# A change to a kernel

A Trainium2 kernel in raw Bass. Each change is traced through the code before it is run; then its result is given, and at the end why.

## The inputs

From the reference program:

~~~python
D_MODEL = 1024
BATCH = 1
SEQ = 256
DEPTH = 2
BLOCK = 128
EPS = 1e-6
ROPE_BASE = 10000.0
MLA_HEADS = 8
MLA_NOPE = 64
MLA_ROPE = 32
MLA_V = 64
MLA_Q_RANK = 384
MLA_KV_RANK = 256
RET_HEADS = 8
RET_DK = 64
RET_DV = 128
SWA_HEADS = 16
SWA_KV_HEADS = 2
SWA_DIM = 64
WINDOW = 128
SB_HEADS = 8
SB_DIM = 64
D_FF = 3584
N_EXPERTS = 8
TOP_K = 2
MOE_BLOCK = 256
AB_SPLITS = (MLA_Q_RANK, MLA_KV_RANK, MLA_ROPE, RET_HEADS * RET_DK, RET_HEADS * RET_DK, RET_HEADS * RET_DV, RET_HEADS * RET_DV)
AB_IN = sum(AB_SPLITS)
AB_MIX = MLA_HEADS * MLA_V + RET_HEADS * RET_DV
CD_SPLITS = (SWA_HEADS * SWA_DIM, SWA_KV_HEADS * SWA_DIM, SWA_KV_HEADS * SWA_DIM, SB_HEADS * SB_DIM, SB_HEADS * SB_DIM, SB_HEADS * SB_DIM)
CD_IN = sum(CD_SPLITS)
CD_MIX = SWA_HEADS * SWA_DIM + SB_HEADS * SB_DIM
kernel_name = "hybrid_mla_retention_swa_stickbreak_moe"
_drawn_inputs = setup_inputs
def setup_inputs(seed: int = 0) -> dict:
    key = jax.random.key(seed)
    ks = iter(jax.random.split(key, 32))
    NE = (DEPTH + 1) // 2
    NO = DEPTH // 2
    def w(shape, fan_in):
        return jax.random.normal(next(ks), shape, jnp.float32) * (fan_in ** -0.5)
    def gain(shape):
        return 1.0 + 0.02 * jax.random.normal(next(ks), shape, jnp.float32)
    return {
        'x': jax.random.normal(next(ks), (BATCH, SEQ, D_MODEL), jnp.float32),
        'ab_norm': gain((NE, D_MODEL)),
        'ab_w_in': w((NE, D_MODEL, AB_IN), D_MODEL),
        'mla_q_norm': gain((NE, MLA_Q_RANK)),
        'mla_w_uq': w((NE, MLA_Q_RANK, MLA_HEADS * (MLA_NOPE + MLA_ROPE)), MLA_Q_RANK),
        'mla_kv_norm': gain((NE, MLA_KV_RANK)),
        'mla_w_ukv': w((NE, MLA_KV_RANK, MLA_HEADS * (MLA_NOPE + MLA_V)), MLA_KV_RANK),
        'ret_gn': gain((NE, RET_HEADS * RET_DV)),
        'ab_w_out': w((NE, AB_MIX, D_MODEL), AB_MIX),
        'ffn_norm': gain((NE, D_MODEL)),
        'ffn_w_gate': w((NE, D_MODEL, D_FF), D_MODEL),
        'ffn_w_up': w((NE, D_MODEL, D_FF), D_MODEL),
        'ffn_w_down': w((NE, D_FF, D_MODEL), D_FF),
        'cd_norm': gain((NO, D_MODEL)),
        'cd_w_in': w((NO, D_MODEL, CD_IN), D_MODEL),
        'swa_sinks': 0.5 * jax.random.normal(next(ks), (NO, SWA_HEADS), jnp.float32),
        'cd_w_out': w((NO, CD_MIX, D_MODEL), CD_MIX),
        'moe_norm': gain((NO, D_MODEL)),
        'moe_router': w((NO, D_MODEL, N_EXPERTS), D_MODEL),
        'moe_w_gate': w((NO, N_EXPERTS, D_MODEL, D_FF), D_MODEL),
        'moe_w_up': w((NO, N_EXPERTS, D_MODEL, D_FF), D_MODEL),
        'moe_w_down': w((NO, N_EXPERTS, D_FF, D_MODEL), D_FF),
        'final_norm': gain((D_MODEL,)),
    }
def setup_inputs(seed=0):
    import zlib
    import numpy as np
    out = dict(_drawn_inputs(seed))
    spreads = {}
    factors = {'mla_q_norm': 8.0,
     'mla_kv_norm': 3.275,
     'ret_gn': 3.955,
     'cd_norm': 3.147,
     'swa_sinks': 26.665,
     'final_norm': 7.989,
     'ffn_norm': 3.0,
     'moe_norm': 4.513}
    for name, (base, spread) in spreads.items():
        noise = np.random.default_rng([zlib.crc32(name.encode()), seed]).standard_normal(out[name].shape)
        drawn = base * np.exp(spread * noise) if base else spread * noise
        out[name] = __import__('jax').numpy.asarray(drawn.astype(out[name].dtype))
    for name, factor in factors.items():
        out[name] = (out[name] * factor).astype(out[name].dtype)
    return out
~~~

## The kernel

This version passes the check below. Parts that the changes do not touch are left out, as marked.

~~~python
from contextlib import ExitStack
import concourse.bass as bass
from concourse import mybir
F32 = mybir.dt.float32
F32R = mybir.dt.float32r
I32 = mybir.dt.int32
U32 = mybir.dt.uint32
ALU = mybir.AluOpType
ACT = mybir.ActivationFunctionType
AX = mybir.AxisListType.X
P = 128
TB = 2
# ... lines 13 to 28 left out
FC = 512
NFC = FF // FC
NE = 8
CAP = 128
PLACES = 96
PARTS = 3
AB_UNITS = 32
UNIT = 1024
NBUF = 4
# ... lines 38 to 42 left out
U_CD_IN = U_FFN + 12 * NFC
# ... lines 44 to 52 left out
CONST_WIDTHS = dict(
    ident=128, g_ab=8, eps=8, incl=128, negones=128, ones=128, before=128, strict=128, iota=328, cos_m=64, sin_m=64,
# ... lines 55 to 62 left out
def trunk(nc, x, consts, decay_t, ab_w_in, w_uq, w_ukv, ab_w_out, f_gate, f_up, f_down,
          cd_w_in, cd_w_out, router, m_gate, m_up, m_down, moe_gain, final_gain, out):
    with ExitStack() as ctx:
# ... lines 66 to 68 left out
        H_AT, XN_AT, XT_AT, SPLIT_AT = 0, 8192, 16384, 32768
# ... lines 70 to 72 left out
        ARENA = CONST_OFF + (CONST_BYTES + 63) // 64 * 64 + 1024
# ... lines 74 to 82 left out
        w_hi = place("w_hi", [P, NBUF, UNIT], F32R, at=SPLIT_AT)
        w_lo = place("w_lo", [P, NBUF, UNIT], F32R, at=SPLIT_AT + 16384)
# ... lines 85 to 89 left out
        def const(name, a=0, b=None):
            o = CONST_AT[name]
            return cst[:, o + a:o + (CONST_WIDTHS[name] if b is None else b)]
# ... lines 93 to 146 left out
        eh = [place(f"eh{i}", [PLACES, FC], at=ARENA + 2048 * i) for i in range(2)]
        hT_hi = [place(f"hT_hi{i}", [P, 4, PLACES], F32R, at=(ARENA + 4096, XT_AT + 4096)[i]) for i in range(2)]
        hT_lo = [place(f"hT_lo{i}", [P, 4, PLACES], F32R, at=(ARENA + 6144, XT_AT + 6144)[i]) for i in range(2)]
        squares = place("squares", [P, D], at=XT_AT)
        g_moe_row = place("g_moe_row", [P, D], at=XT_AT + 12288)
        y_hi = place("y_hi", [PLACES, D], F32R, at=ARENA + 8192)
        y_rows = place("y_rows", [PLACES, D], at=ARENA + 8192)
        xe_rows = place("xe_rows", [P, D], at=XT_AT + 12288)
        y_lo = place("y_lo", [PLACES, D], F32R, at=XT_AT + 12288)
# ... lines 156 to 159 left out
        row_to = place("row_to", [PLACES, 1], U32, at=ARENA + 13504)
        gate_next = place("gate_next", [P, 1], at=ARENA + 13536)
        place_gate = place("place_gate", [PLACES, 1], at=ARENA + 13568)
# ... lines 163 to 165 left out
        pickT = place("pickT", [PLACES, TB, P], F32R, at=ARENA + 14336)
# ... lines 167 to 174 left out
        pb = [ctx.enter_context(nc.psum_tensor(f"bank{i}", [P, 512], F32))[:, :] for i in range(8)]
        def sem(name):
            return ctx.enter_context(nc.semaphore(name))
# ... lines 178 to 223 left out
        gather_banked, gather_hi, gathered, pgt_banked, e_silu, e_prod, h_banked, hT_done, hT_lo_done, y_done, \
            sc_banked, sc_done = (
                sem("e_" + n) for n in ("gather_banked", "gather_hi", "gathered", "pgt_banked", "silu", "prod",
                                        "h_banked", "hT", "hT_lo", "y", "sc_banked", "sc_done"))
# ... lines 228 to 239 left out
        def bc(ap, n, at=1):
# ... lines 241 to 243 left out
        def mm3(out_, a_hi, a_lo, b_hi, b_lo, first, last, **kw):
            nc.tensor.matmul(out_, a_hi, b_hi, start=first, stop=False, **kw)
            nc.tensor.matmul(out_, a_hi, b_lo, start=False, stop=False, **kw)
            return nc.tensor.matmul(out_, a_lo, b_hi, start=False, stop=last, **kw)
        def hi_unit(act, src, buf, width, full, unit):
            act.wait_ge(*full)
            act.wait_ge(unit_used, unit + 1)
            nc.scalar.activation(w_hi[:, buf, 0:width], src, ACT.Copy).then_inc(hi_ready, 1)
        def lo_unit(dve, src, buf, width, unit):
            dve.wait_ge(hi_ready, unit + 1)
            nc.vector.tensor_tensor(w_lo[:, buf, 0:width], src, f32(w_hi[:, buf, 0:width]),
# ... lines 255 to 266 left out
        def turned_act(act, use, gain, dst, ks=range(KD)):
# ... lines 268 to 271 left out
        def turned_dve(dve, use, gain, ks=range(KD)):
# ... lines 273 to 279 left out
        def norm_pe(pe, use, ks=range(KD)):
            for k in ks:
# ... lines 282 to 286 left out
                for tb in range(TB):
                    ins = nc.tensor.transpose(norm_bank(use, k)[:, tb * P:tb * P + P],
                                              h[:, tb, k * P:k * P + P], const("ident"))
# ... lines 290 to 293 left out
        def pair_out(bank, v, a):
            for first in (True, False):
                cols, src = (slice(0, 256), slice(0, 256)) if first else (slice(P, 256), slice(256, 384))
                for r in range(2):
                    ins = nc.tensor.matmul(pb[bank][half_rows(r), cols], v[r][0 if first else 1], a[r][:, src],
                                           start=first, stop=not first, skip_group_check=True)
# ... lines 300 to 457 left out
        def l0_dve(dve):
# ... lines 459 to 468 left out
            def rope(x_, cos, sin, half, a, b, out_, heads=None):
                vs(nc.vector.tensor_tensor(a, x_, cos, ALU.mult))
                vs(nc.vector.tensor_tensor(b[:, :, 0:half], x_[:, :, half:2 * half], sin[:, :, 0:half], ALU.mult))
                vs(nc.vector.tensor_tensor(b[:, :, half:2 * half], x_[:, :, 0:half], sin[:, :, half:2 * half],
# ... lines 473 to 608 left out
        def l0_pe(pe):
            def project(d):
# ... lines 611 to 617 left out
                for kk in range(2):
                    k = 2 * u + kk
                    for tb in range(TB):
                        t, wk = slice(tb * P, tb * P + P), slice(kk * w, kk * w + w)
                        ins = mm3(pb[2 * (c % 2) + tb][:, 0:w], xT_hi[:, k, t], xT_lo[:, k, t],
                                  w_hi[:, u, wk], w_lo[:, u, wk], k == 0, k == KD - 1)
                ins.then_inc(unit_used, 1)
            def output_half(k, n):
# ... lines 626 to 629 left out
                for tb in range(TB):
                    t, w = slice(tb * P, tb * P + P), slice(n * 512, n * 512 + 512)
                    ins = mm3(pb[2 * n + tb], a_hi[:, t], a_lo[:, t], w_hi[:, k % NBUF, w], w_lo[:, k % NBUF, w],
# ... lines 633 to 637 left out
            def output(d):
# ... lines 639 to 642 left out
                for n in range(2):
                    if k == 0:
                        pe.wait_ge(ab_evac, 7 + n)
                    for tb in range(TB):
                        t, w = slice(tb * P, tb * P + P), slice(n * 512, n * 512 + 512)
                        ins = mm3(pb[2 * n + tb], a_hi[:, t], a_lo[:, t], w_hi[:, k % NBUF, w], w_lo[:, k % NBUF, w],
                                  k == 0, k == KM - 1)
                ins.then_inc(unit_used, 1)
            def turn_latent(src, blocks, banks, part):
                pe.wait_ge(ab_evac, part + 1)
                for b in range(blocks):
                    for tb in range(TB):
                        ins = nc.tensor.transpose(
                            pb[banks[b // 2]][:, (b % 2) * 256 + tb * P:(b % 2) * 256 + tb * P + P],
                            src[:, tb, b * P:b * P + P], const("ident"))
# ... lines 658 to 676 left out
            def turn_heads(src, part, banked):
                for i in range(4 * part, 4 * part + 4):
                    for tb in range(TB):
                        c0 = (i % 2) * 256 + tb * P
                        ins = nc.tensor.transpose(pb[qk_banks(part)[i % 4 // 2]][0:MLA_D, c0:c0 + P],
                                                  src[:, tb, i * MLA_D:i * MLA_D + MLA_D], const("ident"))
                ins.then_inc(banked, 1)
            def turn_ret(r):
# ... lines 685 to 687 left out
                for kk in range(2):
                    b = 2 * r + kk
                    for tb in range(TB):
                        ins = nc.tensor.transpose(pb[RT_BANK][:, kk * 256 + tb * P:kk * 256 + tb * P + P],
                                                  rqk[:, tb, b * P:b * P + P], const("ident"))
# ... lines 693 to 699 left out
            def turn(i):
                pe.wait_ge(mla_p, i + 1)
                if i:
                    pe.wait_ge(pT_done, i)
                for b in range(3):
                    ins = nc.tensor.transpose(pb[MLA_PT][:, b * P:b * P + P], p_sb[i % 2][:, b * P:b * P + P],
                                              const("ident"))
                ins.then_inc(pT_banked, 1)
# ... lines 708 to 735 left out
            def turn_mix(g):
                pe.wait_ge(mix_done, g + 1)
                for k in range(4 * g, 4 * g + 4):
                    for tb in range(TB):
                        c0 = (k % 2) * 256 + tb * P
                        ins = nc.tensor.transpose(pb[4 + k // 2][:, c0:c0 + P], mix[:, tb, k * P:k * P + P],
                                                  const("ident"))
                ins.then_inc(mixT_banked, 1)
            for d in range(L0_UNITS):
# ... lines 745 to 775 left out
                if mla_at(d, 1) is not None:
                    if d == 17:
                        pe.wait_ge(qT_done, 2)
                    turn(mla_at(d, 1))
# ... lines 780 to 987 left out
                    nc.vector.tensor_tensor(v, v, bc(const("before"), 2), ALU.mult).then_inc(sp_done, 1)
# ... lines 989 to 1042 left out
        def l1_pe(pe):
            def project(d):
# ... lines 1045 to 1048 left out
                buf = (U_CD_IN + d) % NBUF
# ... lines 1050 to 1057 left out
                for kk, k in enumerate(ks):
# ... lines 1059 to 1062 left out
                    for tb in range(TB):
                        t, wk = slice(tb * P, tb * P + P), slice(kk * w, kk * w + w)
                        ins = mm3(pb[2 * (c % 2) + tb][:, 0:w], xT_hi[:, k, t], xT_lo[:, k, t],
                                  w_hi[:, buf, wk], w_lo[:, buf, wk], k == 0, k == KD - 1)
                ins.then_inc(unit_used, 1)
            def output(d):
                n, kp = OUT1_ORDER[d - CD_UNITS]
                buf = (U_CD_IN + d) % NBUF
# ... lines 1071 to 1078 left out
                for i in range(4):
# ... lines 1080 to 1083 left out
                    ins = mm3(pb[OUT1_BANKS[n][tb]], mixT1_hi[:, k, t], mixT1_lo(k)[:, t],
                              w_hi[:, buf, wk], w_lo[:, buf, wk], k == 0, k == KM - 1)
# ... lines 1086 to 1088 left out
            def turn_in(r):
                for kk in range(2):
                    b = T_BLOCKS[r] + kk
                    for tb in range(TB):
# ... lines 1093 to 1098 left out
                        ins = nc.tensor.transpose(pb[T_BANKS[r]][:, kk * 256 + tb * P:kk * 256 + tb * P + P], src,
                                                  const("ident"))
# ... lines 1101 to 1110 left out
            def turn(i):
                pe.wait_ge(p_done, i + 1)
                if i:
                    pe.wait_ge(pT_done, MLA_H + i)
                for b in range(3):
                    ins = nc.tensor.transpose(pt_bank(i)[:, b * P:b * P + P],
                                              p_sb1[i % 2][:, 1 + b * P:1 + b * P + P], const("ident"))
                ins.then_inc(pT_banked, 1)
# ... lines 1119 to 1124 left out
            def z_scores(j):
                if j:
                    pe.wait_ge(t_done, j)
                for part in range(2):
                    for i in (j, j + 1):
                        r, z = half_rows(i), pb[Z_BANKS[i % 2]]
                        q, k = cT[r, 10 + i // 2, :], cT[r, 14 + i // 2, :]
                        if part == 0:
                            nc.tensor.matmul(z[:, 0:256], k[:, 0:P], q[:, 0:256], start=True, stop=False,
                                             skip_group_check=True)
                        else:
                            ins = nc.tensor.matmul(z[:, 256:384], k[:, P:256], q[:, P:256], start=False, stop=False,
                                                   skip_group_check=True)
                ins.then_inc(z_banked, 2)
            def log_after(j):
                pe.wait_ge(sp_done, j + 1)
                z, sp_ = pb[Z_BANKS[j % 2]], sb_sp[j % 3]
                nc.tensor.matmul(z[:, 0:256], const("incl"), sp_[:, 0:256], start=False, stop=False,
                                 skip_group_check=True)
                nc.tensor.matmul(z[:, P:256], const("negones"), sp_[:, 256:384], start=False, stop=False,
                                 skip_group_check=True)
                nc.tensor.matmul(z[:, 256:384], const("incl"), sp_[:, 256:384], start=False, stop=True,
                                 skip_group_check=True).then_inc(acc_banked, 1)
# ... lines 1148 to 1155 left out
            for d in range(L1_UNITS):
# ... lines 1157 to 1192 left out
                if swa_at(d, 1) is not None:
                    if d == 8:
                        pe.wait_ge(cT_act, 1)
                    turn(swa_at(d, 1))
# ... lines 1197 to 1226 left out
        def f_hi(act, kind, c, first, units=range(4)):
            for u in units:
# ... lines 1229 to 1236 left out
                nc.scalar.activation(f_split(w_hi, u), f_block(kind, u), ACT.Copy).then_inc(hi_ready, 1)
        def f_lo(dve, kind, first, units=range(4)):
            for u in units:
# ... lines 1240 to 1243 left out
                nc.vector.tensor_tensor(f_split(w_lo, u), f_block(kind, u), f32(f_split(w_hi, u)),
                                        ALU.subtract).then_inc(split_ready, 1)
        def f_gate_first(pe):
            def products(j, ks):
                pe.wait_ge(split_ready, U_FFN + j + 1)
                for k in ks:
                    pe.wait_ge(xT_done, KD + k + 1)
                    w = slice(k * P, k * P + P)
                    nc.tensor.matmul(pb[j], w_hi[:, j, w], xT_both[:, :, k, :], start=k == 0, stop=False,
                                     skip_group_check=True)
                    ins = nc.tensor.matmul(pb[j][:, 0:256], w_lo[:, j, w], xT_hi[:, k, :], start=False,
                                           stop=k == KD - 1, skip_group_check=True)
# ... lines 1256 to 1264 left out
        def f_gate_up(pe, kind, c, first):
            for j in range(4):
# ... lines 1267 to 1271 left out
                for k in range(KD):
                    w = slice(k * P, k * P + P)
                    nc.tensor.matmul(pb[j], w_hi[:, j, w], xT_both[:, :, k, :], start=k == 0, stop=False,
                                     skip_group_check=True)
                    ins = nc.tensor.matmul(pb[j][:, 0:256], w_lo[:, j, w], xT_hi[:, k, :], start=False,
                                           stop=k == KD - 1, skip_group_check=True)
                ins.then_inc(unit_used, 1)
        G_LAST = U_FFN + 8 + 12 * (NFC - 2)
        def f_down_pe(pe, first, start, stop, fT_hi=fT_hi, fT_lo=fT_lo):
            for t in range(4):
                pe.wait_ge(split_ready, first + t + 1)
                for tb in range(TB):
                    for n in range(2):
                        w, tk = slice(n * 512, n * 512 + 512), slice(tb * P, tb * P + P)
                        ins = mm3(pb[4 + 2 * tb + n], fT_hi[:, t, tk], fT_lo[:, t, tk], w_hi[:, t, w],
                                  w_lo[:, t, w], start and t == 0, stop and t == 3, skip_group_check=True)
                ins.then_inc(unit_used, 1)
        def f_down_last(pe, first):
            for n in range(2):
                for t in range(4):
                    if n == 0:
                        pe.wait_ge(split_ready, first + t + 1)
                    for tb in range(TB):
                        w, tk = slice(n * 512, n * 512 + 512), slice(tb * P, tb * P + P)
                        ins = mm3(pb[4 + 2 * tb + n], fT_last_hi[:, t, tk], fT_last_lo[:, t, tk], w_hi[:, t, w],
                                  w_lo[:, t, w], False, t == 3, skip_group_check=True)
# ... lines 1298 to 1363 left out
        def f_diag_dve(dve):
            inverse_rms(dve, 1)
            dve.wait_ge(rstd_done, 2)
            for tb in range(TB):
                nc.vector.tensor_scalar(f_diag[:, tb, :], const("ident"), rstd[:, tb:tb + 1], None,
# ... lines 1369 to 1493 left out
        def m_hi(act, item, q, units=slice(0, 4)):
            for m, u, n, buf in m_units(item)[units]:
                hi_unit(act, m_src(m, u), buf, UNIT, m_loaded(m, q), UPE * q + (U_MOE + n))
        def m_lo(dve, item, q, units=slice(0, 4)):
            for m, u, n, buf in m_units(item)[units]:
                lo_unit(dve, m_src(m, u), buf, UNIT, UPE * q + (U_MOE + n))
        LAST = NFC - 1
# ... lines 1501 to 1516 left out
        def turn_rows(pe, r):
            for kk in range(4):
                k = 4 * r + kk
                ins = nc.tensor.transpose(pb[2 + r][:, kk * P:kk * P + P], xe_rows[:, k * P:k * P + P],
                                          const("ident"))
# ... lines 1522 to 1524 left out
        def prepare_pick(dve, e, part):
            for tb in range(TB):
                nc.vector.tensor_scalar(pick[:, tb, :], const("iota", PLACES * part + 1, PLACES * part + CAP + 1),
# ... lines 1528 to 1570 left out
        def moe_act(act, part):
            def silu_(c, q):
                act.wait_ge(*m_used("g", c, q))
                act.wait_ge(h_banked, 7 * q + max(c, 1))
                nc.scalar.activation(eh[c % 2], pb[2 * (c % 2)][0:PLACES], ACT.Silu).then_inc(e_silu, 1)
            def turned(c, q):
                act.wait_ge(h_banked, 7 * q + (c + 2))
# ... lines 1578 to 1581 left out
                nc.scalar.activation(hT_hi[c % 2].rearrange("p j t -> p (j t)"), pb[6][:, 0:4 * PLACES], ACT.Copy).then_inc(hT_done, 1)
            def outputs(q, last):
                act.wait_ge(row_ready, q + 1)
                for n in range(2):
                    if last and n == 0:
                        act.wait_ge(y_left, part + 1)
                    else:
                        act.wait_ge(*m_used("d", LAST, q))
                    dst = y_hi if last else y_rows
                    nc.scalar.activation(dst[:, n * 512:n * 512 + 512], pb[4 + n][0:PLACES], ACT.Copy,
                                         scale=place_gate).then_inc(y_scaled, 1)
            def expert(e, q, last):
                for c in range(1, NFC):
                    m_hi(act, ("g", c), q)
                    m_hi(act, ("u", c), q)
                    turned(c - 1, q)
                    silu_(c, q)
                    m_hi(act, ("d", c - 1), q)
                m_hi(act, ("d", LAST), q, slice(0, 2))
                turned(LAST, q)
                m_hi(act, ("d", LAST), q, slice(2, 4))
# ... lines 1603 to 1621 left out
            most = fullest(act, part)
            expert(NE - 1, q0 + NE - 1, True)
            if part:
                act.wait_ge(sc_done, 4 * part + 8)
            return most
        def moe_dve(dve, part):
            def product(c, q):
                dve.wait_ge(*m_used("u", c, q))
                dve.wait_ge(e_silu, 7 * q + (c + 1))
                nc.vector.tensor_tensor(eh[c % 2], eh[c % 2], pb[2 * (c % 2) + 1][0:PLACES], ALU.mult).then_inc(e_prod, 1)
            def rest(c, q):
                dve.wait_ge(hT_done, 7 * q + (c + 1))
                nc.vector.tensor_tensor(hT_lo[c % 2].rearrange("p j t -> p (j t)"), pb[6][:, 0:4 * PLACES],
                                        f32(hT_hi[c % 2].rearrange("p j t -> p (j t)")),
                                        ALU.subtract).then_inc(hT_lo_done, 1)
            def outputs_rest(q):
                for n in range(2):
                    w = slice(n * 512, n * 512 + 512)
                    dve.wait_ge(y_scaled, 2 * q + (n + 3))
                    nc.vector.scalar_tensor_tensor(out=y_lo[:, w], in0=pb[4 + n][0:PLACES], scalar=place_gate,
                                                   in1=f32(y_hi[:, w]), op0=ALU.mult,
                                                   op1=ALU.subtract).then_inc(y_done, 1)
            def add():
                dve.wait_ge(h_back, 16 * (part + 1))
                for s in range(4):
                    tb, w = s % 2, slice((s // 2) * 512, (s // 2) * 512 + 512)
                    dve.wait_ge(sc_banked, 4 * part + (s + 1))
                    nc.vector.tensor_tensor(h[:, tb, w], h[:, tb, w], pb[SC_BANKS[s]], ALU.add).then_inc(sc_done, 1)
            def expert(e, q, last):
                for c in range(1, NFC):
                    m_lo(dve, ("g", c), q)
                    if c == 1:
                        product(0, q)
                    m_lo(dve, ("u", c), q)
                    rest(c - 1, q)
                    if c < LAST:
                        m_lo(dve, ("d", c - 1), q)
                        product(c, q)
                    if c == 1:
                        if last:
                            dve.wait_ge(pgt_banked, part + 1)
                            nc.vector.tensor_scalar(pickT.rearrange("p b t -> p (b t)"), pb[7][0:PLACES, 0:256], 0.0, None,
                                                    ALU.is_gt).then_inc(pickT_done, 1)
                        else:
                            prepare_pick(dve, e + 1, part)
                    if c == 2:
                        dve.wait_ge(row_free, q + (1 - part))
                        nc.vector.tensor_copy(place_gate, gate_next[0:PLACES])
                        nc.vector.tensor_copy(row_to, row_next[0:PLACES]).then_inc(row_ready, 1)
                    if c == 3 and not last:
                        dve.wait_ge(row_ready, q + 1)
                        rows_dve(dve, e + 1, q + 1, part)
                m_lo(dve, ("d", LAST - 1), q, slice(0, 3))
                product(LAST, q)
                m_lo(dve, ("d", LAST - 1), q, slice(3, 4))
                m_lo(dve, ("d", LAST), q, slice(0, 2))
                rest(LAST, q)
                m_lo(dve, ("d", LAST), q, slice(2, 4))
                if last:
                    outputs_rest(q)
                    add()
                    return
                for r in range(2):
                    gather_dve(dve, r, q + 1)
                m_lo(dve, ("g", 0), q + 1)
                m_lo(dve, ("u", 0), q + 1)
            q0 = NE * part
            if part:
                prepare_pick(dve, 0, part)
                m_lo(dve, ("g", 0), q0)
            for r in range(2):
                gather_dve(dve, r, q0)
            if not part:
                gates(dve)
            m_lo(dve, ("u", 0), q0)
            rows_dve(dve, 0, q0, part)
            with dve.Fori(0, NE - 1) as e:
                expert(e, e + q0, False)
            most = fullest(dve, part)
            expert(NE - 1, q0 + NE - 1, True)
            dve.wait_ge(sc_done, 4 * part + 8)
            return most
        def moe_pe(pe, part):
            def gate_up(kind, c, q, units=slice(0, 4)):
                bank = pb[2 * (c % 2) + (kind == "u")]
                for m, u, n, buf in m_units((kind, c))[units]:
                    pe.wait_ge(split_ready, UPE * q + (U_MOE + n + 1))
                    for kk in range(2):
                        k = 4 * plan[m][2] + 2 * u + kk
                        w = slice(kk * 512, kk * 512 + 512)
                        ins = mm3(bank, xe_hi[:, k, :], xe_lo[:, k, :], w_hi[:, buf, w], w_lo[:, buf, w],
                                  k == 0, k == KD - 1)
                    ins.then_inc(unit_used, 1)
            def turn(c, q):
                pe.wait_ge(e_prod, 7 * q + (c + 2))
                if c:
                    pe.wait_ge(hT_lo_done, 7 * q + c)
                for j in range(4):
                    ins = nc.tensor.transpose(pb[6][:, j * PLACES:j * PLACES + PLACES], eh[c % 2][:, j * P:j * P + P],
                                              const("ident")[0:PLACES, 0:PLACES])
                ins.then_inc(h_banked, 1)
            def down(c, q, units=slice(0, 4)):
                pe.wait_ge(hT_lo_done, 7 * q + (c + 1))
                if c == 0:
                    pe.wait_ge(y_scaled, 2 * q + 2)
                for m, u, n, buf in m_units(("d", c))[units]:
                    t = 2 * plan[m][2] + u
                    pe.wait_ge(split_ready, UPE * q + (U_MOE + n + 1))
                    for nn in range(2):
                        w = slice(nn * 512, nn * 512 + 512)
                        ins = mm3(pb[4 + nn][0:PLACES], hT_hi[c % 2][:, t, :], hT_lo[c % 2][:, t, :], w_hi[:, buf, w],
                                  w_lo[:, buf, w], c == 0 and t == 0, c == LAST and t == 3)
                    ins.then_inc(unit_used, 1)
            def down_last(q):
                pe.wait_ge(hT_lo_done, 7 * q + (LAST + 1))
                units = m_units(("d", LAST))
                for t, nn in ((0, 0), (0, 1), (1, 0), (1, 1), (2, 0), (3, 0), (2, 1), (3, 1)):
                    m, u, n, buf = units[t]
                    w = slice(nn * 512, nn * 512 + 512)
                    if nn == 0:
                        pe.wait_ge(split_ready, UPE * q + (U_MOE + n + 1))
                    ins = mm3(pb[4 + nn][0:PLACES], hT_hi[LAST % 2][:, t, :], hT_lo[LAST % 2][:, t, :], w_hi[:, buf, w],
                              w_lo[:, buf, w], False, t == 3)
                    if (t, nn) == (3, 0):
                        ins.then_inc(y_left, 1)
                    if nn:
                        ins.then_inc(unit_used, 1)
            def scatter():
                pe.wait_ge(pickT_done, part + 1)
                for s in range(4):
                    tb, w = s % 2, slice((s // 2) * 512, (s // 2) * 512 + 512)
                    if tb == 0:
                        pe.wait_ge(y_done, 2 * part + s // 2 + 1)
                    nc.tensor.matmul(pb[SC_BANKS[s]], pickT[:, tb, :], y_hi[:, w], start=True, stop=False)
                    nc.tensor.matmul(pb[SC_BANKS[s]], pickT[:, tb, :], y_lo[:, w], start=False,
                                     stop=True).then_inc(sc_banked, 1)
            def expert(q, last):
                for c in range(1, NFC):
                    pe.wait_ge(e_prod, 7 * q + c)
                    gate_up("g", c, q)
                    turn(c - 1, q)
                    if c == 1 and last:
                        pe.wait_ge(rows_done, q + 1)
                        pe.wait_ge(pick_done, 2 * q + 2)
                        for tb in range(TB):
                            ins = nc.tensor.transpose(pb[7][0:PLACES, tb * P:tb * P + P], pick[:, tb, 0:PLACES], const("ident"))
                        ins.then_inc(pgt_banked, 1)
                    if c == 2 and not last:
                        pe.wait_ge(rows_done, q + 1)
                        rows_pe(pe, q + 1)
                    gate_up("u", c, q)
                    if c < LAST:
                        down(c - 1, q)
                down(LAST - 1, q, slice(0, 2))
                turn(LAST, q)
                down(LAST - 1, q, slice(2, 4))
                if last:
                    down_last(q)
                    scatter()
                    return
                pe.wait_ge(rows_in, 16 * (q + (1 - part)))
                for r in range(2):
                    turn_rows(pe, r)
                down(LAST, q)
                first(q + 1)
                gate_up("u", 0, q + 1)
            def first(q):
                pe.wait_ge(gathered, 2 * q + 1)
                pe.wait_ge(e_prod, 7 * q + 1)
                gate_up("g", 0, q, slice(0, 2))
                pe.wait_ge(gathered, 2 * q + 2)
                gate_up("g", 0, q, slice(2, 4))
            q0 = NE * part
            pe.wait_ge(rows_scaled, TB)
            pe.wait_ge(pick_done, 2 * q0 + 2)
            pe.wait_ge(sc_done, 4 * part + 4)
            if part:
                pe.wait_ge(y_done, 2 * part)
            for r in range(2):
                gather_pe(pe, r)
            first(q0)
            pe.wait_ge(gates_done, 1)
            rows_pe(pe, q0)
            gate_up("u", 0, q0)
            with pe.Fori(0, NE - 1) as e:
                expert(e + q0, False)
            most = fullest(pe, part)
            expert(q0 + NE - 1, True)
            return most
        lg, gt, eq, rank, sel = (rt[:, a:b] for a, b in ((36, 52), (64, 192), (192, 320), (320, 336), (336, 352)))
        lmax, shf, ex, num, den, rden, cmax, pos1 = (
            rt[:, a:b] for a, b in ((352, 354), (356, 372), (372, 388), (388, 404), (404, 406), (406, 408),
                                    (408, 409), (412, 428)))
        def route_pe(pe):
            def logits(ks):
                for k in ks:
                    pe.wait_ge(xT_hi_done, 3 * KD + k + 1)
                    for tb in range(TB):
                        ins = nc.tensor.matmul(pb[tb][:, 0:NE], xT32[:, xT32_at[k], tb * P:tb * P + P],
                                               router_sb[:, k, :], start=k == 0, stop=k == KD - 1)
                return ins
            def turn_right(tb):
                pe.wait_ge(h_done, 11 + tb)
                for k in range(4, KD):
                    ins = nc.tensor.transpose(norm_bank(3, k)[:, tb * P:tb * P + P], h[:, tb, k * P:k * P + P],
                                              const("ident"))
                    if tb and k % 2:
                        ins.then_inc(xT_banked, 1)
            pe.wait_ge(router_in, 16)
            turn_right(0)
            logits(range(2))
            turn_right(1)
            logits(range(2, KD)).then_inc(logits_banked, 1)
            pe.wait_ge(sel_done, 1)
            s0, s1 = sel[:, 0:NE], sel[:, NE:2 * NE]
            nc.tensor.matmul(pb[5][:, 0:16], const("strict"), sel, start=True, stop=False, skip_group_check=True)
            nc.tensor.matmul(pb[5][:, 8:16], const("ones"), s0, start=False, stop=False, skip_group_check=True)
            nc.tensor.matmul(pb[5][:, 16:24], const("ones"), s0, start=False, stop=False, skip_group_check=True)
            nc.tensor.matmul(pb[5][:, 16:24], const("ones"), s1, start=False, stop=True,
                             skip_group_check=True).then_inc(pos_banked, 1)
        def route_act(act):
            nc.scalar.preload_act_table(ACT.Sqrt)
            for tb in range(TB):
                act.wait_ge(h_done, 11 + tb)
                nc.scalar.activation(xn[:, tb, :], h[:, tb, :], ACT.Square,
                                     accum_out=ss[:, tb:tb + 1]).then_inc(sq_done, 1)
            act.wait_ge(sq_done, 8)
            nc.scalar.activation(rms, ss, ACT.Sqrt, bias=const("eps", 0, 1), scale=1.0 / D).then_inc(rms_done, 1)
            m_hi(act, ("g", 0), 0)
            act.wait_ge(shifted, 1)
            nc.scalar.activation(ex, shf, ACT.Exp).then_inc(exp_logits, 1)
        def route_dve(dve):
            x32_dve(dve, range(4, KD))
            inverse_rms(dve, 3)
# ... lines 1856 to 1912 left out
        def overflow(eng, body, most):
            with eng.If(most > PLACES):
# ... lines 1915 to 1932 left out
        block = ctx.enter_context(nc.Block())
        @block.sync
# ... lines 1935 to 2026 left out
        @block.scalar
        def _(act):
# ... lines 2029 to 2052 left out
            with act.If(most <= PLACES):
# ... lines 2054 to 2058 left out
        @block.gpsimd
        def _(gp):
            overflow(gp, moe_gp, moe_gp(gp, 0))
        @block.tensor
        def _(pe):
            pe.sem_inc(unit_used, NBUF)
            pe.sem_inc(h_banked, 1)
# ... lines 2066 to 2074 left out
        @block.vector
        def _(dve):
# ... lines 2077 to 2080 left out
            dve.sem_inc(e_prod, 1)
# ... lines 2082 to 2098 left out
            with dve.If(most <= PLACES):
# ... lines 2100 to 2104 left out
def shape_tables(np):
    i = np.arange(P)
    row, col = i[:, None], i[None, :]
    f = np.float32
    t = {}
    t["ident"] = (row == col).astype(f)
# ... lines 2111 to 2172 left out
~~~

## The check

Each version is built for the chip and then run in the instruction-level simulator with its race detector on. The run must end, and the outputs must be finite and agree with the reference within bounds. A version can fail by a data race, a semaphore race, a deadlock, NaN or inf, wrong values, a read of memory that it has not written, or a refusal by the build. The simulator fills memory that was never written with NaN and refuses most reads of bytes that still belong to an earlier tile. The race detector takes semaphore waits and drains, with what follows from them, as order. Queue order serves between TensorE's matmuls and transposes, except in the row-tile case below; on another engine it does not order a compute instruction's write after an earlier compute instruction's read, whatever the distance. It also counts as data races, when nothing orders them, two engines on one PSUM bank and 32-partition quadrant, reads included; two matmuls from different row tiles of one tiling mode into one bank and quadrant; and two Pool instructions in which different Q7 cores both read or both write the same 16 partitions, the cores being counted from each operand's start partition. A wait on an engine's compute instruction covers its earlier compute instructions. Most reads of SBUF or PSUM bytes last written under another tensor's name are refused, padding included.

## Change 1, to the kernel above

~~~diff
--- before.py
+++ after.py
@@ -1727,10 +1727,16 @@
                 for m, u, n, buf in m_units(("d", c))[units]:
                     t = 2 * plan[m][2] + u
                     pe.wait_ge(split_ready, UPE * q + (U_MOE + n + 1))
-                    for nn in range(2):
-                        w = slice(nn * 512, nn * 512 + 512)
-                        ins = mm3(pb[4 + nn][0:PLACES], hT_hi[c % 2][:, t, :], hT_lo[c % 2][:, t, :], w_hi[:, buf, w],
-                                  w_lo[:, buf, w], c == 0 and t == 0, c == LAST and t == 3)
+                    for turn_ in range(2):
+                        for p in range(3):
+                            for nn in range(2):
+                                r = slice(64 * (nn ^ turn_), 64 * (nn ^ turn_) + 64)
+                                w = slice(nn * 512, nn * 512 + 512)
+                                x_ = (hT_hi, hT_hi, hT_lo)[p][c % 2][r, t, :]
+                                w_ = (w_hi, w_lo, w_hi)[p][r, buf, w]
+                                ins = nc.tensor.matmul(pb[4 + nn][0:PLACES], x_, w_, skip_group_check=True,
+                                                       start=c == 0 and t == 0 and turn_ == 0 and p == 0,
+                                                       stop=c == LAST and t == 3 and turn_ == 1 and p == 2)
                     ins.then_inc(unit_used, 1)
             def down_last(q):
                 pe.wait_ge(hT_lo_done, 7 * q + (LAST + 1))
~~~

### Trace

**Step 1. The diff, hunk by hunk.**
There is one hunk, in `down(c, q, units)` of `moe_pe`. The two `mm3` calls per unit, one per `nn`, become twelve `nc.tensor.matmul` calls in loops `turn_`, `p`, `nn`. Each takes a 64-partition slice `r` of `hT_hi`/`hT_lo` and of `w_hi`/`w_lo`. The outputs are still `pb[4]` and `pb[5]`, partitions 0 to 95. `start` and `stop` are rewritten and `skip_group_check=True` is added. `ins.then_inc(unit_used, 1)` stays after the loops. No semaphore, buffer or address changes, and `down_last` is unchanged.

**Step 2. Is the arithmetic still the same sum?**
For one `t` and `nn`, `mm3` formed hi·hi, hi·lo and lo·hi over 128 contraction rows. The new tuples are `(hT_hi, hT_hi, hT_lo)[p]` and `(w_hi, w_lo, w_hi)[p]`, which give those same three products.

For nn=0, `nn ^ turn_` is 0 and then 1, so the slices are rows 0-63 and then 64-127. For nn=1 it is 1 and then 0, so they are rows 64-127 and then 0-63. Each bank receives both halves of all three products exactly once. `w` still picks columns 0-511 for bank 4 and 512-1023 for bank 5. The sum is complete.

**Step 3. Are `start` and `stop` right?**
With c=0 and t=0, `start` is true at turn_=0, p=0, once for nn=0 (bank 4) and once for nn=1 (bank 5). These are different banks, so neither clear reaches the other's bits. Each later call has `start=False`, including turn_=1, p=0.

M=96 touches quadrants 0 to 2, and both halves write the same 96 partitions, so the bits set by the first half make the second half accumulate. A middle trip, c=3 and t=2, has no start or stop, as before. For c=LAST and t=3, `stop` comes at turn_=1, p=2 for both banks. The flags are right if the instructions take effect in program order. That condition is examined in step 6.

**Step 4. Operand shapes and positions.**
`hT_hi[c % 2]` is `[P, 4, PLACES]`, so `[r, t, :]` is 64 by 96. `w_hi` is `[P, NBUF, UNIT]`, so `[r, buf, w]` is 64 by 512. Both operands of each call use the same `r`, starting at partition 0 or 64. The Trainium skill's tensor engine page takes the row tile from the operands' start partition and allows 0, 32, 64 and 96. The output starts at partition 0 and fills 512 fp32 columns, one bank. The existing `z_scores` also slices with `half_rows(i)`.

All bytes read are ones that the old call read, behind the same waits: `hT_lo_done >= 7*q + (c+1)` and `split_ready >= UPE*q + (U_MOE+n+1)`. No new unwritten read appears.

`down_last` continues the banks' sums with `start=False` and without `skip_group_check`, while `down` now sets that flag. What the group check makes of this mixture is not printed, so nothing is concluded from it.

**Step 5. Which array tiles do the twelve matmuls use?**
With K=64 the instruction occupies half of the array's rows. Call rows 0-63 tile A and rows 64-127 tile B. For one unit the order is:

1. turn_=0, p=0: A to bank 4, B to bank 5.
2. turn_=0, p=1: A to bank 4, B to bank 5.
3. turn_=0, p=2: A to bank 4, B to bank 5.
4. turn_=1, p=0: B to bank 4, A to bank 5.
5. turn_=1, p=1: B to bank 4, A to bank 5.
6. turn_=1, p=2: B to bank 4, A to bank 5.

Inside one `turn_`, simultaneous A and B target different banks, which is evidently the intent. Successive writes to a bank within that turn come from the same row tile, so queue order serves there.

**Step 6. What orders the swap between turn_=0 and turn_=1?**
Take q=0, c=0, t=0. Call 5 (turn_=0, p=2, nn=0) writes bank 4, partitions 0-95, from tile A. Call 6 (turn_=0, p=2, nn=1) writes bank 5 from tile B. Call 7 (turn_=1, p=0, nn=0) writes bank 4, the same partitions and columns, from tile B.

Can program order close this? The check accepts queue order between TensorE's matmuls and transposes except across row tiles of one tiling mode in one bank and quadrant, and calls 5 and 7 are in different row tiles and both write bank 4. Could call 6 carry the order? It follows call 5 only across row tiles, so the chain A(5), B(6), B(7) has no usable first link. Is there a wait? The only wait in the loop is `pe.wait_ge(split_ready, ...)`, before `for turn_`; none stands between the turns, and the only increment is after all twelve calls.

The Trainium skill's PSUM page says that different row tiles may not access one PSUM bank at the same time and that software must keep them apart. It reports the collision error, or silently wrong sums, for two TensorE writes from different row tiles of one tiling mode into one bank and quadrant. Both halves here are 64-row tiles with the same M, so the mode is the same. The tensor engine page's statement that matmuls complete in program order does not close this, since accesses may still overlap, and the check names this pair as a race.

Calls 6 and 8 repeat the fault in bank 5: tile B and then tile A.

**Step 7. Do the unit boundaries add to it?**
At the end of t=0 the last call into bank 4 comes from tile B (turn_=1, p=2). At t=1, turn_=0, p=0, bank 4 is written from tile A. Between them stands `split_ready` for the next unit, a wait on VectorE's split, which need not follow these matmuls. It may already be satisfied, since four buffers can be prepared ahead. This is a second unordered pair, though it is not needed for the finding.

A middle trip, such as c=3, behaves like the first. For non-last experts `down(LAST, q)` also runs this body. The last expert's `down_last` uses full 128-row operands, but its earlier `down` calls have the same swap.

**Step 8. Remaining users of the banks and buffers.**
ScalarE's `outputs` and VectorE's `outputs_rest` read banks 4 and 5. The former wait on `m_used("d", LAST, q)` or `y_left`, the latter on `y_scaled`.

The reuse of `w_hi` and `w_lo` hangs on `unit_used`, still raised once per unit by the final call. Since a wait on an engine's compute instruction covers its earlier compute instructions, this closes the cross-engine side. The counts are unchanged, so no deadlock arises from the edit. The name `r` is local to `down`, and `turn_` does not hide the function `turn`.

**Step 9. Weighing.**
The sums, flags, shapes and counts hold. What does not hold is the handover of bank 4 from the lower row tile to the upper, and of bank 5 in the opposite direction, inside every unit of the first `down(0, q)` onward. No wait can separate the two, on any schedule. An objection to the group flags is only possible. The forecast is that the race detector reports two matmuls from different row tiles in one PSUM bank and quadrant, before any comparison of outputs.

Verdict before the run: it fails with a data race (chance of passing: 4 in 100).

### Result

The version failed with a data race.

~~~text
PsumBankConflict: PSUM bank conflict (core 0): PE WRITE(bank4) and the earlier PE WRITE(bank4) both use PSUM bank 4, partitions 0-31, and nothing orders them: the earlier instruction is PE instruction #2797 and engine PE is only synchronized with PE instructions through #2774. PSUM collision: two Tensor Engine matmuls from different row tiles (stationary operands at SBUF partitions 0 and 64, tiling mode 64x128) write the same PSUM bank quadrant (partitions 0-95 and 0-95) without ordering. The PE array runs different row tiles of one tiling mode concurrently; on trn2 this is NRT error 1004 (PSUM_COLLISION) at 4 or more fp32 columns per matmul and silently wrong sums at 1-2 columns.
Prior Instruction I-8301 :  PE Matmult out=[dt.float32@bank4_set:[[512, 96], [1, 512]]] in=[dt.float32r@w_hi_53_set+2048:[[4096, 64], [1, 512]], dt.float32r@hT_lo0_129_set:[[384, 64], [1, 96]]] start_tensor_calc=False stop_tensor_calc=False tile_size=(64, 128) tile_position=(0, 0) 
Current Instruction I-8303 :  PE Matmult out=[dt.float32@bank4_set:[[512, 96], [1, 512]]] in=[dt.float32r@w_hi_53_set+264192:[[4096, 64], [1, 512]], dt.float32r@hT_hi0_127_set+24576:[[384, 64], [1, 96]]] start_tensor_calc=False stop_tensor_calc=False tile_size=(64, 128) tile_position=(64, 0) 
~~~

## Trying a fix

Steps 6 and 7 found this fault: I-8301 is call 5 (`hT_lo0`, position (0, 0)) and I-8303 call 7 (`hT_hi0`, position (64, 0)), both into bank 4. The cure is one completion wait per swap, and keeping each bank's row tile across unit boundaries.

~~~diff
--- before.py
+++ after.py
@@ -223,7 +223,7 @@
             sem(n) for n in ("h_out", "xn_out", "rows_in", "added", "row_free", "h_back"))
         gather_banked, gather_hi, gathered, pgt_banked, e_silu, e_prod, h_banked, hT_done, hT_lo_done, y_done, \
-            sc_banked, sc_done = (
+            sc_banked, sc_done, halves_done = (
                 sem("e_" + n) for n in ("gather_banked", "gather_hi", "gathered", "pgt_banked", "silu", "prod",
-                                        "h_banked", "hT", "hT_lo", "y", "sc_banked", "sc_done"))
+                                        "h_banked", "hT", "hT_lo", "y", "sc_banked", "sc_done", "halves"))
         posm = rt[:, 0:16].rearrange("p (e t) -> p e t", t=TB)
         class Steps:
@@ -1729,7 +1729,10 @@
                     pe.wait_ge(split_ready, UPE * q + (U_MOE + n + 1))
                     for turn_ in range(2):
+                        if turn_:
+                            pe.wait_ge(halves_done, 4 * NFC * q + (4 * (c - part) + t + 1))
                         for p in range(3):
                             for nn in range(2):
-                                r = slice(64 * (nn ^ turn_), 64 * (nn ^ turn_) + 64)
+                                half = nn ^ turn_ ^ (t % 2)
+                                r = slice(64 * half, 64 * half + 64)
                                 w = slice(nn * 512, nn * 512 + 512)
                                 x_ = (hT_hi, hT_hi, hT_lo)[p][c % 2][r, t, :]
@@ -1738,4 +1741,6 @@
                                                        start=c == 0 and t == 0 and turn_ == 0 and p == 0,
                                                        stop=c == LAST and t == 3 and turn_ == 1 and p == 2)
+                        if not turn_:
+                            ins.then_inc(halves_done, 1)
                     ins.then_inc(unit_used, 1)
             def down_last(q):
~~~

The sixth call's increment covers calls 1 to 6 before tiles swap; `t % 2` makes each unit begin with the row tile its bank last used. A non-last expert adds 28 increments, a last one 24, hence `- 4 * part`. A wrong count would deadlock. The residual risks are the group check and the change from half-row tiles to full-row `down_last`, which the first fault may have hidden. Passing is likely. Chance of passing: 83 in 100.

The patched version stopped with an error in the simulator.

~~~text
RuntimeError: I-10069: start=False matmul into bank4 outside an open accumulation group in that PSUM bank (none started, already stopped, or the data belongs to another group): missing start=True?
~~~

### A second try, on top of the first

The first fault is gone: the run passed I-8303 and shows a second one that the race hid. I-10069 is a `start=False` matmul into bank 4 that the group check holds outside any open group. Every `down` call carries change 1's `skip_group_check=True`, while `down_last` goes through `mm3` without it and with `start` False. So the last expert opens bank 4's sum in `down(0)` unseen by the check, and the first checked call is `down_last`'s, at t=0, nn=0. The message names no line, but no other printed call into bank 4 fits. Each bank holds one group over the same 96 partitions and 512 columns, started once and stopped once, so the flag is not needed. Removing it restores the check; setting it in `down_last` would loosen one.

~~~diff
--- before.py
+++ after.py
@@ -1738,5 +1738,5 @@
                                 x_ = (hT_hi, hT_hi, hT_lo)[p][c % 2][r, t, :]
                                 w_ = (w_hi, w_lo, w_hi)[p][r, buf, w]
-                                ins = nc.tensor.matmul(pb[4 + nn][0:PLACES], x_, w_, skip_group_check=True,
+                                ins = nc.tensor.matmul(pb[4 + nn][0:PLACES], x_, w_,
                                                        start=c == 0 and t == 0 and turn_ == 0 and p == 0,
                                                        stop=c == LAST and t == 3 and turn_ == 1 and p == 2)
~~~

With checked calls, `down(0)` opens each bank's group at `turn_` 0, p 0, both row halves accumulate into it, and `down(LAST)` or `down_last` closes it at t=3. The operand bytes, flags and semaphore counts stay. The open points are how the check takes two row tiles in one group, and the passage to full-row matmuls in `down_last`. Neither is likely to fail. Chance of passing: 85 in 100.

The patched version passed the check.

The run confirms that the wait, the carried-over row tile and the checked group flags pass together; no run tested `t % 2` alone, none shows that the overflow parts with their `- 4 * part` ran, and the patched version was not run on a chip. The patch cures the fault. The two half-row tiles stay. It gives up any overlap between the turns of a unit. The second step changes no operand, `start` or `stop` flag, or wait: it only puts `down`'s calls back under the group check, and the race is cured by the first step alone. The first try's "A wrong count would deadlock" is only half right: a count too high would deadlock, but one too low would let the wait pass early and leave the race. Both the count and `t % 2` need `t` to run from 0 to 3 in order, which rests on `m_units` and `plan` in left-out lines; the run that passed agrees with it.

## Why change 1 failed

The deciding rule, in the message and in the Trainium skill's PSUM page, is that different row tiles of one tiling mode must not write one bank and quadrant unordered. Before the change `mm3` worked on all 128 rows, so queue order served.

The second fault has its own rule: a checked `start=False` matmul needs a group that a checked call opened.

A chip would be harmed by the first: that page reports error 1004 at four or more fp32 columns, and these write 512.

The trace in hindsight. Step 6 decided it. The doubt in step 4 was well placed: the build let the mixture of group flags through, but the simulator refused it once the race was gone, so step 9's flags held as arithmetic but not under the check. Step 9 also goes too far with "No wait can separate the two": none did in that version, and the patched version adds one. Step 7's second pair and the bank 5 swap were not reported by themselves, because the first conflict ended the version. The patched version orders the bank 5 swap with the same wait and has no swap at the unit boundary.

To carry over. When matmuls from different row tiles of one tiling mode write one PSUM bank and 32-partition quadrant, whether or not they add to one sum, check whether a wait orders the last write from one row tile before the first from the other, because queue order does not. Check too that a sum which a checked `start=False` matmul continues was opened by a checked call.
